# A change to a kernel

A Trainium2 kernel in raw Bass. Each change is traced through the code before it is run; then its result is given, and at the end why.

## The inputs

From the reference program:

~~~python
D_MODEL = 1024
BATCH = 1
SEQ = 512
DEPTH = 1
FOX_HEADS = 8
FOX_HEAD_DIM = 64
FOX_WIDTH = FOX_HEADS * FOX_HEAD_DIM
DIFF_HEADS = 4
DIFF_QK_DIM = 64
DIFF_V_DIM = 2 * DIFF_QK_DIM
DIFF_WIDTH = DIFF_HEADS * DIFF_V_DIM
BRANCH_WIDTH = 512
N_BRANCHES = 2
BLOCK_Q = 128
ROPE_THETA = 10000.0
NORM_EPS = 1e-6
SUBLN_EPS = 1e-5
SPLIT_SIZES = [
    FOX_WIDTH,
    FOX_WIDTH,
    FOX_WIDTH,
    FOX_HEADS,
    FOX_WIDTH,
    DIFF_HEADS * 2 * DIFF_QK_DIM,
    DIFF_HEADS * 2 * DIFF_QK_DIM,
    DIFF_WIDTH,
    DIFF_WIDTH,
    N_BRANCHES * D_MODEL,
]
N_IN = sum(SPLIT_SIZES)
SPLIT_POINTS = [int(v) for v in np.cumsum(SPLIT_SIZES)[:-1]]
MEM_LEN = 256
A_HEADS = 8
A_HEAD_DIM = 64
A_WIDTH = A_HEADS * A_HEAD_DIM
MOBA_BLOCK = 256
MOBA_TOPK = 3
Q_BLOCK = 128
G_HEADS = 4
G_WIDTH = D_MODEL - A_WIDTH
G_HEAD_V = G_WIDTH // G_HEADS
G_KEY_WIDTH = G_WIDTH // 2
G_HEAD_K = G_KEY_WIDTH // G_HEADS
G_GATE_RANK = 16
G_GATE_NORM = 16.0
G_CHUNK = 64
X_HEADS = 4
def setup_inputs(seed=0):
    out = dict(first_inputs(seed))
    for name, value in second_inputs(seed + 1).items():
        if name != "x":
            out[name + "_2"] = value
    return out
def setup_inputs(seed=0):
    import zlib
    import numpy as np
    out = dict(_drawn_inputs(seed))
    spreads = {}
    factors = {'b_gate_2': 3.925,
     'g_norm_2': 4.151,
     'norm_xattn_2': 8.0,
     'norm_mem_2': 8.0,
     'norm_mlp_2': 6.568}
    for name, (base, spread) in spreads.items():
        noise = np.random.default_rng([zlib.crc32(name.encode()), seed]).standard_normal(out[name].shape)
        drawn = base * np.exp(spread * noise) if base else spread * noise
        out[name] = __import__('jax').numpy.asarray(drawn.astype(out[name].dtype))
    for name, factor in factors.items():
        out[name] = (out[name] * factor).astype(out[name].dtype)
    return out
~~~

## The kernel

This version passes the check below. Parts that the changes do not touch are left out, as marked.

~~~python
from contextlib import ExitStack
import math
import numpy as np
import concourse.bass as bass
from concourse import mybir
F32 = mybir.dt.float32
F32R = mybir.dt.float32r
BF16 = mybir.dt.bfloat16
I32 = mybir.dt.int32
ALU = mybir.AluOpType
ACT = mybir.ActivationFunctionType
AX = mybir.AxisListType.X
P = 128
T = 512
NT = T // P
D = 1024
KT = D // P
MEM = 256
HD = 64
FF_CHUNKS = 4
# ... lines 21 to 30 left out
HALF = 1024
# ... lines 32 to 35 left out
class Plan:
# ... lines 37 to 42 left out
    def half(self, name, n=1, raw=True):
# ... lines 44 to 59 left out
    def t_halves(self, name, kind, n=1):
        for _ in range(n):
            self.group(name, kind)
            self.half(name)
# ... lines 64 to 115 left out
        self.unit, self.group, self.part, self.place = unit, group, part, place
def filling_at(attention, m):
    place = 0
# ... lines 119 to 135 left out
    return fill, head
BEHIND_LEVEL = [("ka2", 0), ("rg", 0), ("ka2", 1), ("rg", 1), ("rg", 2), ("rg", 3)]
BY_TILES = [(0, 0), (0, 1), (1, 0), (1, 1), (0, 2), (0, 3), (1, 2), (1, 3)]
# ... lines 139 to 148 stand in the diff
def make_plan():
    p = Plan()
    p.m_quarters("va", "AD")
    p.t_halves("fa", "D")
    p.t_halves("qa", "AD", 2)
    p.t_halves("ka", "AD", 2)
    p.attention("fox_pv", "AD", 32, 1, "fox")
    p.t_halves("qb", "AD", 4)
    p.t_halves("kb", "AD", 4)
    p.m_quarters("vb", "AD")
    p.attention("diff_pv", "A", 16, 1, "diff")
    p.t_halves("zb", "A")
    for _ in range(4):
        p.t_halves("gates", "A", 4)
# ... lines 163 to 169 left out
    p.t_halves("kg", "A")
    p.group("gup", "D", 2)
    p.group("bias", "D")
    p.t_halves("kg", "A")
    p.m_quarters("vg", "A")
    p.t_halves("qa2", "AD", 2)
    for name, _ in BEHIND_LEVEL:
        p.t_halves(name, "A" if name == "rg" else "AD")
    p.m_quarters("va2", "AD")
    p.attention("moba_pv", "AD", 32, 1, "moba")
    p.m_products("out2", "D", 2)
    p.t_halves("kx", "AD", 8)
    p.m_quarters("vx", "AD", 2, tiles=2)
    p.t_halves("xq", "AD", 4)
# ... lines 184 to 190 stand in the diff
S0 = {"fox": 0, "diff": 32, "moba": 64, "x": 96}
R0 = {"norm1": 0, "fox": 8, "diff": 40, "mix": 56, "moba": 64, "mem": 96, "nx": 100, "x": 108, "nmlp": 124}
H0 = {"norm1": 0, "mix": 4, "mem": 8, "nx": 10, "nmlp": 14}
# ... lines 194 to 197 left out
    half = HD // 2
# ... lines 199 to 212 left out
    def __init__(self, half=0, step=0, act=0, dve=0):
        self.half, self.step, self.act, self.dve = half, step, act, dve
HERE = Offsets()
def gate_offsets(i):
    return Offsets(half=i * 12, step=i * 16, act=i * 8, dve=i * 8)
def two_blocks_kernel(nc, a, out):
# ... lines 219 to 230 left out
    G, K_, ST, AN, DN = PLAN.groups, PLAN.kind, PLAN.group_step, PLAN.act_n, PLAN.dve_n
    U, LAST, RAW, OF_RAW = PLAN.halves, PLAN.half_last_step, PLAN.raw_of, PLAN.half_of_raw
    with ExitStack() as ctx:
# ... lines 234 to 246 left out
        def sem(name):
            return ctx.enter_context(nc.semaphore(name))
# ... lines 249 to 251 left out
        B = {}
        act8 = [P, KT, T]
        B |= region(
            [("h_hi", act8, F32R), ("h_lo", act8, F32R)],
            [("yg_hi", [P, 4, T], F32R), ("yg_lo", [P, 4, T], F32R), ("x_acc", [P, NT, D], F32)],
            [("junk3", [P, T], BF16), ("gain3", [P, D], F32)])
        B |= region(
            [("q_st", act8, F32R), ("k_hh", act8, F32R), ("k_l", act8, F32R),
             ("v_hl", [P, NT, 2 * T], F32R), ("z_b", [P, 4, T], F32)],
            [("y_hi", act8, F32R), ("y_lo", act8, F32R), ("m_hi", act8, F32R), ("m_lo", act8, F32R)],
# ... lines 262 to 264 left out
            [("pad_g", [P, 12 * T], F32), ("g_q", [P, 2, T], F32), ("g_k", [P, 2, T], F32), ("g_b", [P, 2, T], F32),
             ("g_d", [P, 2, 2, T], F32), ("g_z", [P, 2, 2, T], F32), ("g_qe", [P, 2, T], F32),
             ("g_v", [P, NT, T], F32), ("g_mask", [P, len(LEVELS) + 1, P], I32)],
# ... lines 268 to 274 stand in the diff
            [("pt_hi", [P, 2, PT_COLS], F32R), ("pt_lo", [P, 2, PT_COLS], F32R), ("p0", [P, P_COLS], F32),
             ("px", [P, P_COLS + 2 * T], F32)],
            [("x_m", [P, NT, D], F32), ("h_m", [P, 2, D], F32), ("y_m", [P, NT, D], F32)],
# ... lines 278 to 318 left out
        lin = ctx.enter_context(nc.psum_tensor("lin", [P, 4, T], F32))
# ... lines 320 to 327 left out
        lin_step = sem("lin_step")
        act_evac = sem("act_evac")
        dve_evac = sem("dve_evac")
# ... lines 331 to 396 left out
        ge_done = sem("ge_done")
        gz_done = sem("gz_done")
        mem_in_s = sem("mem_in_s")
# ... lines 400 to 410 stand in the diff
            return ap.bitcast(F32)
        def blocks(buf, slot, i):
            base = buf[:, slot, P * i:P * i + P]
# ... lines 414 to 454 left out
        def split_done(engine, u, off=HERE):
            engine.wait_ge(w_lo_s, u + 1 + off.half)
        def slot_free(engine, u, off=None):
            if u >= SLOTS:
                engine.wait_ge(lin_step, LAST[u - SLOTS] + (off or HERE).step)
        assert gate_offsets(1).half % SLOTS == 0
        def w_raw_of(u):
# ... lines 462 to 467 stand in the diff
        def down_step(it, n, part=1):
            if n == len(DOWN) - 1:
                return LAST[down_half(it, n, 1)] - 1 + part
            return LAST[down_half(it, n, part)]
        def u_block(row, col):
            return B["u_raw"][:, 4 * col:4 * col + 4, 256 * row:256 * row + 256]
        def down_bank(name, tile):
            g0 = G["mlp"][0]
            return {"z": sc[:, tile, :], "q": tr[:, tile, :], "r": lin[:, (g0 + tile) % 4, :],
                    "v": lin[:, (g0 + 2 + tile) % 4, :]}[name]
        block = ctx.enter_context(nc.Block())
        @block.sync
        def _(sp):
            def load_half(u, src, off=None):
# ... lines 482 to 484 left out
                if off is not None:
                    sp.sem_inc(w_slot_free, 1)
                k, n = src.shape[1], src.shape[2]
                dst = w_raw_of(u)[:, :].rearrange("p (k n) -> p k n", k=k)
                sp.dma_start(dst, src).then_inc(w_loaded[r % 2], 16)
            for t in range(NT):
                sp.dma_start(B["x_m"][:, t, :], x_in[:, t, :]).then_inc(x_in_s[t], 16)
            for u in range(2):
                load_half(u, source(*PLAN.half_name[u]))
            for n, name in enumerate(("lambda_q1", "lambda_k1", "lambda_q2", "lambda_k2")):
                sp.dma_start(B["lam_v"][:, n, :], a[name][0:1, :].partition_broadcast(P)).then_inc(small_in2, 16)
            with nc.allow_non_contiguous_dma(reason="one column of a few hundred bytes each"):
                sp.dma_start(b_forget[0:8, :], column("b_forget")).then_inc(small_in, 16)
                sp.dma_start(g_subln[:, :], column("g_subln")).then_inc(small_in, 16)
                sp.dma_start(b_gate[:, :], a["b_gate_2"].rearrange("l (t p) -> p (l t)", p=P)).then_inc(small_in, 16)
                sp.dma_start(g_gain[:, :], column("g_norm_2")).then_inc(small_in, 16)
            sp.dma_start(rp_table[0:32, :], a["rp_table_2"]).then_inc(small_in, 16)
            for u in range(2, U["gates"][0]):
                load_half(u, source(*PLAN.half_name[u]))
            with sp.Fori(0, 2) as i:
# ... lines 505 to 510 left out
            for u in range(U["out1"][0], U["mlp"][0]):
                load_half(u, source(*PLAN.half_name[u]))
            def load_down(it, place, part):
                if it == 0:
# ... lines 515 to 523 stand in the diff
                    .then_inc(wd_loaded[2 * place + part], 16)
# ... lines 525 to 534 stand in the diff
            sp.wait_ge(out_done, 16 * NT)
            sp.wait_ge(x1_parked, 16 * NT)
            sp.wait_ge(beta_out, 32)
        @block.gpsimd
        def _(pool):
            own = [0]
            def link(ins):
                own[0] += 1
                ins.then_inc(pool_self, 1)
# ... lines 544 to 548 left out
            def normalise(v, s, p):
                pool.wait_ge(s_rec, v + 1)
                pool.tensor_scalar(p, p, rden[:, s:s + 1], 1.0, ALU.mult, ALU.mult).then_inc(s_norm, 1)
# ... lines 552 to 579 left out
            def keys_of(name, n, c):
                pool.wait_ge(act_evac, AN[G[name][c]])
# ... lines 582 to 592 left out
            for c in range(8):
                pool.wait_ge(act_evac, AN[G["qb"][0] + c])
# ... lines 595 to 597 left out
                pool.tensor_tensor(t_b, t_b, B["rope_s"][:, :], ALU.mult).then_inc(rot_mul, 1)
# ... lines 599 to 621 left out
            for h in range(4):
                ins = pool.memset(diagonal(B["g_a"], h), 0.0)
            ins.then_inc(gla_const, 1)
# ... lines 625 to 634 left out
            for t in range(NT):
                root(N0["nx"] + t)
            for m in range(16):
# ... lines 638 to 678 stand in the diff
        def _(pe):
            def bank(g, cols=T):
                return lin[:, g % 4, 0:cols]
            def claim(g, off=HERE):
# ... lines 683 to 685 left out
                if "D" in K_[k]:
                    pe.wait_ge(dve_evac, DN[k] + off.dve)
                else:
                    pe.wait_ge(act_evac, AN[k] + off.act)
# ... lines 690 to 732 left out
            def gate_group(u, g, first, off):
                if first is not None:
                    pe.wait_ge(act_evac, AN[g - 4] + off.act)
                    pe.wait_ge(dve_evac, DN[G["gates"][0] - 1] - 3 + first + off.dve)
# ... lines 737 to 833 left out
            def heads_ready(q, k, h, place):
                pe.wait_ge(dve_evac, max(DN[G[q][h // 2]], DN[G[k][h // 2]]))
# ... lines 836 to 841 left out
            def stacked_values(g, g_v, r, h, values):
                claim(g)
                pe.wait_ge(dve_evac, DN[g_v])
# ... lines 845 to 852 left out
            def attention(name, tiles, scores, turn, values):
                for m in range(tiles + 5):
# ... lines 855 to 859 left out
                    if at is not None:
# ... lines 861 to 865 left out
                        elif phase == "xo_a":
                            if at.place == 4:
                                pe.wait_ge(dve_evac, DN[G["x_pv"][3]])
# ... lines 869 to 909 left out
            pe.wait_ge(dve_evac, DN[G["vb"][3]])
# ... lines 911 to 946 left out
            pe.wait_ge(act_evac, AN[G["glr"][0]])
# ... lines 948 to 1051 left out
            def x_scores(m):
                h, i = m // 4, m % 4
                s = S0["x"] + m
                if i == 0:
                    pe.wait_ge(dve_evac, DN[G["xq"][2 * h + 1]])
# ... lines 1057 to 1066 left out
            def x_values(h):
                pe.wait_ge(tr_lo, R0["x"] + 4 * h + 4)
                for dv in range(2):
                    g = G["x_pv"][2 * h + dv]
                    claim(g)
                    for j in range(2):
                        c = slice(256 * h + P * dv, 256 * h + P * dv + P)
                        k = slice(T * j, T * j + T)
                        mm = three(bank(g), B["xv_hi"][:, j, c], B["xv_lo"][:, j, c], B["xpt_hi"][:, h % 2, k],
# ... lines 1076 to 1078 left out
            pe.wait_ge(dve_evac, DN[G["x_pv"][7]])
# ... lines 1080 to 1083 left out
            def mlp_down(it):
                for n, product in enumerate(DOWN):
                    pe.wait_ge(u_lo_s, UP_SPLITS * it + product.splits)
                    if n == 0:
# ... lines 1088 to 1104 stand in the diff
                        for k in range(2):
                            f = 2 * part + k
                            mm = three(down_bank(product.banks, tile), B["u_hi"][:, product.side, f, c],
                                       B["u_lo"][:, product.side, f, c], wh[:, k, :], wl[:, k, :],
                                       f == 0, f == 3)
                        return mm
                    if n < len(DOWN) - 1:
                        for part in range(2):
                            split_done(pe, down_half(it, n, part))
# ... lines 1114 to 1116 left out
                    else:
                        for tile in range(2):
                            for part in range(2):
                                split_done(pe, down_half(it, n, part))
                                mm = part_of_tile(part, tile)
                            mm.then_inc(lin_step, 1)
            start_on_half("nmlp", lambda t: B["h_m3"][:, t - 2, :], [("mlp", n) for n in range(4)], (1, 2))
# ... lines 1124 to 1132 stand in the diff
        def _(act):
            own = [0]
            def link(ins):
                own[0] += 1
                ins.then_inc(act_self, 1)
# ... lines 1138 to 1140 left out
            def bank(g, cols=T):
                return lin[:, g % 4, 0:cols]
            def after_vector(g, off=HERE):
                act.wait_ge(dve_evac, DN[g] + off.dve)
# ... lines 1145 to 1152 left out
            def row(name):
                return a[name][0:1, :].partition_broadcast(P) if len(a[name].shape) == 2 else \
                    a[name].rearrange("(o d) -> o d", o=1).partition_broadcast(P)
            def square_sum(q, n, x, junk, half=0):
                if q > 0:
                    act.wait_ge(sq_done, q)
                act.activation(junk, x, ACT.Square, accum_out=sumsq[:, n, half:half + 1]).then_inc(sq_done, 1)
# ... lines 1160 to 1165 left out
            def q_hi(place, x, c, scale, heads=(0, 1)):
                for head in heads:
                    rows = slice(64 * head, 64 * head + 64)
                    ins = act.activation(queries(place, 2 * c + head)[rows], x[rows], ACT.Copy, scale=scale)
                return ins
            def k_hi(place, x, c, heads=(0, 1)):
                for head in heads:
                    rows = slice(64 * head, 64 * head + 64)
                    ins = act.activation(keys(place, 2 * c + head)[rows], x[rows], ACT.Copy)
# ... lines 1175 to 1205 left out
            def lower_half(g, tmp):
                act.activation(tmp, lin[64:128, g % 4, :], ACT.Copy).then_inc(act_evac, 1)
# ... lines 1208 to 1211 left out
            def copy_lin(g, out, scale=1.0):
                step(g)
                act.activation(out, bank(g), ACT.Copy, scale=scale).then_inc(act_evac, 1)
            def head_squares(y, sq):
                for h in range(4):
                    act.activation(sq(h), y[:, h, :], ACT.Square).then_inc(sq_t, 1)
# ... lines 1218 to 1224 left out
            def values_hi(name):
                for t in range(NT):
# ... lines 1227 to 1229 left out
                    act.activation(out, bank(g).rearrange("p (h d) -> p h d", h=8), ACT.Copy).then_inc(act_evac, 1)
# ... lines 1231 to 1251 left out
            act.wait_ge(dve_evac, DN[G["fa"][0]])
            soft_log(B["y_0"][0:8, 0, :], B["y_0"][0:8, 1, :], B["y_0"][0:8, 2, :], fa_ln)
            next_hi("fa", 0)
            def queries_hi(name, c):
                step(G[name][c])
                q_hi(place_of(name), bank(G[name][c]), c, HD ** -0.5).then_inc(act_evac, 1)
            def keys_hi(name, c):
                step(G[name][c])
                k_hi(place_of(name), bank(G[name][c]), c).then_inc(act_evac, 1)
# ... lines 1261 to 1289 left out
            def second_head_hi(names, k):
                g, c = G[names[k // 2]][2 + k % 2], 2 + k % 2
                place = place_of(names[0])
                ins = q_hi(place, bank(g), c, HD ** -0.5, (1,)) if k < 2 else k_hi(place, bank(g), c, (1,))
                ins.then_inc(act_evac, 1)
# ... lines 1295 to 1307 left out
            act.wait_ge(act_evac, AN[G["za"][3]])
# ... lines 1309 to 1311 left out
            def rope_hi_part(c):
                act.wait_ge(rope_done, c + 1)
                x = B["t_a"][:, c % 2, :]
                ins = q_hi(1, x, c, HD ** -0.5) if c < 4 else k_hi(1, x, c - 4)
                ins.then_inc(rope_hi, 1)
            for c in range(8):
# ... lines 1318 to 1321 left out
                for quarter in range(4):
                    rows = slice(32 * quarter, 32 * quarter + 32)
                    other = 32 * (quarter ^ 1)
                    ins = act.activation(B["t_b"][rows, c % 2, :], lin[other:other + 32, g % 4, :], ACT.Copy)
                ins.then_inc(act_evac, 1)
# ... lines 1327 to 1437 left out
            act.activation(B["g_lr"][0:16, :], lin[0:16, G["glr"][0] % 4, :], ACT.Copy).then_inc(act_evac, 1)
# ... lines 1439 to 1444 left out
            act.wait_ge(dve_evac, DN[G["gup"][1]])
# ... lines 1446 to 1493 left out
            act.wait_ge(act_evac, AN[G["rg"][3]])
# ... lines 1495 to 1497 left out
            for h in range(4):
                act.wait_ge(pv_done, h + 1)
                act.activation(B["g_d"][:, h // 2, h % 2, :], sum_bank(h), ACT.Square).then_inc(sq_t, 1)
# ... lines 1501 to 1552 left out
            for t in range(NT):
                for c in (2 * t, 2 * t + 1):
                    step(G["kx"][c])
                    act.activation(B["xk_hi"][:, c, :], bank(G["kx"][c], MEM), ACT.Copy).then_inc(act_evac, 1)
# ... lines 1557 to 1608 left out
            for t in range(2, 4):
                turned_tile_hi("nmlp", t, B["h_hi"])
            def down_hi(it, k):
                n, part = divmod(k, 2)
# ... lines 1613 to 1620 stand in the diff
                if k + 4 < OPS:
                    down_hi(it, k + 4)
                elif it + 1 < FF_CHUNKS:
                    split_hi(U["mlp"][8 * (it + 1) + k + 4 - OPS])
            def u_sum_hi(it, n, side, block):
                act.wait_ge(s_made, 4 * it + n + 1)
                act.activation(B["u_hi"][:, side, :, :], u_block(*block), ACT.Copy).then_inc(u_hi_s, 1)
            for it in range(FF_CHUNKS):
                for c in range(8):
                    g = G["mlp"][8 * it + c]
# ... lines 1631 to 1637 stand in the diff
                    else:
                        act.activation(B["u_hi"][:, A12:A22 + 1, c - 4, :], u.rearrange("p (r t) -> p r t", r=2),
                                       ACT.Copy).then_inc(u_hi_s, 1)
                        down_hi(it, c - 4)
                    if c == 5:
                        u_sum_hi(it, 0, S3, (0, 0))
# ... lines 1644 to 1659 stand in the diff
                x = B["x_res"][:, tile, T * half:T * half + T]
                squares[0] += 1
# ... lines 1662 to 1670 stand in the diff
        def _(dve):
            own = [0]
            def link(ins):
                own[0] += 1
                ins.then_inc(dve_self, 1)
# ... lines 1676 to 1683 left out
            def bank(g, cols=T):
                return lin[:, g % 4, 0:cols]
            def after_scalar(g, off=HERE):
                dve.wait_ge(act_evac, AN[g] + off.act)
            def variance(n, halves=1, done=var_done):
# ... lines 1689 to 1691 left out
                dve.tensor_scalar(var[:, n:n + 1], src, 1.0 / D, EPS, ALU.mult, ALU.add).then_inc(done, 1)
            def normed(name, t, out, x, gain, places=2):
# ... lines 1694 to 1697 left out
                dve.scalar_tensor_tensor(out, x, rstd[:, n:n + 1], gain, ALU.mult, ALU.mult).then_inc(h_ready, 1)
            def turned_tile_lo(name, t, hi, lo):
                for half in range(2):
# ... lines 1701 to 1703 left out
                    dve.tensor_tensor(lo[:, k, c], tr[:, r % 2, :].rearrange("p (b c) -> p b c", b=4),
                                      as_f32(hi[:, k, c]), ALU.subtract).then_inc(tr_lo, 1)
# ... lines 1706 to 1713 left out
            def k_lo(place, x, c):
                for head in range(2):
                    rows = slice(64 * head, 64 * head + 64)
                    ins = lo_part(keys_rest(place, 2 * c + head)[rows], x[rows], keys(place, 2 * c + head)[rows])
                return ins
            def queries_lo(name, c):
                after_scalar(G[name][c])
                q_lo(place_of(name), bank(G[name][c]), c, HD ** -0.5).then_inc(dve_evac, 1)
            def keys_lo(name, c):
                after_scalar(G[name][c])
                k_lo(place_of(name), bank(G[name][c]), c).then_inc(dve_evac, 1)
# ... lines 1725 to 1730 left out
            def probs_lo(r, m):
                h, i = m // 4, m % 4
                dve.wait_ge(tr_hi, r + 1)
                dve.tensor_tensor(blocks(B["pt_lo"], h % 2, i),
                                  tr[:, r % 2, 0:P * (i + 1)].rearrange("p (j c) -> p j c", c=P),
                                  as_f32(blocks(B["pt_hi"], h % 2, i)), ALU.subtract).then_inc(tr_lo, 1)
# ... lines 1737 to 1753 left out
            def stacked_out(name, tmp):
                def f(h):
                    g = G[name][h]
                    after_scalar(g)
                    dve.tensor_tensor(B["y_0"][64 * (h % 2):64 * (h % 2) + 64, h // 2, :], lin[0:64, g % 4, :],
                                      tmp[0:64, h % 2, :], ALU.add).then_inc(dve_evac, 1)
# ... lines 1760 to 1770 left out
            def values_lo(name):
                for t in range(NT):
# ... lines 1773 to 1775 left out
                    dve.tensor_tensor(v[:, :, 1, :], bank(g).rearrange("p (h d) -> p h d", h=8),
                                      as_f32(v[:, :, 0, :]), ALU.subtract).then_inc(dve_evac, 1)
            def head_norms(n, y, root, heads=range(4)):
                for h in heads:
                    dve.wait_ge(root_done, 4 * n + h + 1)
                    dve.tensor_tensor(y[:, h, :], y[:, h, :], root(h), ALU.mult).then_inc(y_norm, 1)
# ... lines 1782 to 1811 left out
            dve.tensor_reduce(lam_d[:, :], pairs[:, :, 0, :], AX, ALU.add).then_inc(lam_ready, 1)
# ... lines 1813 to 1821 left out
            dve.tensor_scalar(fx, lin[0:8, g % 4, :], b_forget[0:8, :], None, ALU.add).then_inc(dve_evac, 1)
# ... lines 1823 to 1845 left out
            dve.wait_ge(dve_evac, DN[G["fox_pv"][7]])
            dve.wait_ge(za_silu, 1)
            for c in range(4):
                y = B["y_0"][:, c, :]
                dve.tensor_tensor(y, y, B["y_1"][:, c, :], ALU.mult).then_inc(ya_gated, 1)
            dve.wait_ge(rope_in, 32)
            def rope_lo_part(c):
                dve.wait_ge(rope_hi, c + 1)
                x = B["t_a"][:, c % 2, :]
                ins = q_lo(1, x, c, HD ** -0.5) if c < 4 else k_lo(1, x, c - 4)
                ins.then_inc(rope_lo, 1)
            for c in range(8):
# ... lines 1858 to 1862 left out
                dve.tensor_tensor(x, bank(g), B["rope_c"][:, :], ALU.mult).then_inc(dve_evac, 1)
# ... lines 1864 to 2033 left out
            last = B["g_b"][:, :, P - 1:T:P].rearrange("p t (n o) -> p t n o", o=1)
            b4 = B["g_b"][:, :, :].rearrange("p t (n c) -> p t n c", c=P)
            for dt in range(2):
                ins = dve.tensor_tensor(B["g_d"][:, 0, dt, :].rearrange("p (n c) -> p n c", c=P),
# ... lines 2038 to 2045 left out
            for dt in range(2):
# ... lines 2047 to 2049 left out
                ins = dve.tensor_scalar(kx[:, 2, :], kd[:, P:2 * P], g_tail[:, dt, 2:3], None, ALU.mult)
            ins.then_inc(gz_done, 1)
# ... lines 2052 to 2097 left out
            def moba_fill(k):
# ... lines 2099 to 2106 left out
                dve.tensor_tensor(x, x, bank(G["out2g"][k - 4]), ALU.add).then_inc(dve_evac, 1)
# ... lines 2108 to 2129 left out
            def add_to_x(g, t, j, off=HERE):
                step(g, off)
                x = B["x_res"][:, t, T * j:T * j + T]
                dve.tensor_tensor(x, x, bank(g), ALU.add).then_inc(dve_evac, 1)
            def moba_part(n):
# ... lines 2135 to 2137 left out
                dve.tensor_tensor(B["x_res"][:, t, c], B["x_acc"][:, t, c], bank(g), ALU.add).then_inc(dve_evac, 1)
            dve.wait_ge(y_lo_s, 16)
            dve.wait_ge(dve_evac, DN[G["out2g"][7]])
# ... lines 2141 to 2158 left out
            for t in range(NT):
                for c in (2 * t, 2 * t + 1):
                    after_scalar(G["kx"][c])
                    lo_part(B["xk_lo"][:, c, :], bank(G["kx"][c], MEM), B["xk_hi"][:, c, :]).then_inc(dve_evac, 1)
# ... lines 2163 to 2166 left out
            for j in range(2):
                for q in range(3):
                    next_lo("vx", 4 * j + q)
                for t in range(2):
                    g, c = G["vx"][2 * j + t], slice(T * j, T * j + T)
                    after_scalar(g)
                    lo_part(B["xv_lo"][:, t, c], bank(g), B["xv_hi"][:, t, c]).then_inc(dve_evac, 1)
                next_lo("vx", 4 * j + 3)
            def x_queries_lo(c):
                g = G["xq"][c]
                after_scalar(g)
                lo_part(B["xq_lo"][:, c, :], bank(g), B["xq_hi"][:, c, :], (D // 4) ** -0.5).then_inc(dve_evac, 1)
# ... lines 2179 to 2181 left out
            def x_lo(m):
# ... lines 2183 to 2186 left out
                dve.tensor_tensor(lo, tr[:, r % 2, 0:MEM].rearrange("p (j c) -> p j c", j=2), as_f32(hi),
                                  ALU.subtract).then_inc(tr_lo, 1)
            def x_out_lo(h):
                for dv in range(2):
                    g = G["x_pv"][2 * h + dv]
                    after_scalar(g)
                    lo_part(B["h_lo"][:, 2 * h + dv, :], bank(g), B["h_hi"][:, 2 * h + dv, :]).then_inc(dve_evac, 1)
# ... lines 2194 to 2230 left out
            def down_lo(it, k):
                n, part = divmod(k, 2)
                u = down_half(it, n, part)
                dve.wait_ge(w_hi_s, u + 1)
                lo_part(w_lo[u % SLOTS][:, :], wd(DOWN[n].place, part), w_hi[u % SLOTS][:, :]).then_inc(w_lo_s, 1)
            def behind_down_lo(it, k):
                if k + 4 < OPS:
                    down_lo(it, k + 4)
                elif it + 1 < FF_CHUNKS:
                    split_lo(U["mlp"][8 * (it + 1) + k + 4 - OPS])
            def u_sum_lo(it, count, side, block):
                dve.wait_ge(u_hi_s, UP_SPLITS * it + count)
                lo_part(B["u_lo"][:, side, :, :], u_block(*block), B["u_hi"][:, side, :, :]).then_inc(u_lo_s, 1)
            def of_x(row, col):
# ... lines 2245 to 2262 stand in the diff
                        split_lo(U["mlp"][8 * it + c + 4])
                    else:
# ... lines 2265 to 2296 stand in the diff
                dve.scalar_tensor_tensor(x, x, rstd[:, r:r + 1], B["gain3"][:, :], ALU.mult, ALU.mult)\
                    .then_inc(final_ready, 1)
            dve.wait_ge(gain_in[5], 16)
# ... lines 2300 to 2323 left out
~~~

## The check

Each version is built for the chip and then run in the instruction-level simulator with its race detector on. The run must end, and the outputs must be finite and agree with the reference within bounds. A version can fail by a data race, a semaphore race, a deadlock, NaN or inf, wrong values, a read of memory that it has not written, or a refusal by the build. The simulator fills memory that was never written with NaN and refuses most reads of bytes that still belong to an earlier tile.

## Change 1, to the kernel above

~~~diff
--- before.py
+++ after.py
@@ -139,10 +139,11 @@
 class Product:
     def __init__(self, banks, side, splits, place):
         self.banks, self.side, self.splits, self.place = banks, side, splits, place
-A11, A12, A22, S1, S2, S3, S4 = range(7)
-B11, B12, B21, B22 = range(4)
+A11, A12, A22, S1, S2, S3 = range(6)
+S4 = A11
+B11, B12, B21, B22, T1 = range(5)
 DOWN = [Product("z", A11, 4, B11), Product("q", S3, 7, B12), Product("r", A12, 9, B21), Product("z", S2, 10, B11),
-        Product("v", A22, 9, B21), Product("z", S1, 11, B11), Product("q", S4, 12, B22)]
+        Product("v", A22, 9, B21), Product("z", S1, 11, T1), Product("q", S4, 12, B22)]
 OPS = 2 * len(DOWN)
 UP_SPLITS = 12
 FINAL_ORDER = [2, 3, 0, 1]
@@ -184,7 +185,7 @@
     p.attention("x_pv", "AD", 16, 2, "x")
     p.m_by_tiles("xo_b", "D")
     for _ in range(FF_CHUNKS):
-        p.t_halves("mlp", "AD", 8)
+        p.t_halves("mlp", "A", 8)
         p.seven_products("down")
     return p
 PLAN = make_plan()
@@ -268,7 +269,8 @@
             [("qk2", [P, 4, 3, 2, T], F32R), ("v_hl2", [P, NT, 2 * T], F32R), ("z_2", [P, 2, T], F32)],
             [("xq_hi", act8, F32R), ("xq_lo", act8, F32R), ("xk_hi", [P, KT, MEM], F32R),
              ("xk_lo", [P, KT, MEM], F32R), ("xv_hi", [P, 2, D], F32R), ("xv_lo", [P, 2, D], F32R)],
-            [("u_raw", act8, F32), ("u_hi", [P, 7, 4, 256], F32R), ("u_lo", [P, 7, 4, 256], F32R)],
+            [("u_raw", act8, F32), ("u_hi", [P, 6, 4, 256], F32R), ("u_lo", [P, 6, 4, 256], F32R),
+             ("wd_t1", [P, 2, HALF], F32)],
             [("pad_z", [P, 34 * T], F32), ("bias_b", [P, 4 * 256], F32R)])
         small = [P, T]
         B |= region(
@@ -400,11 +402,15 @@
         u_hi_s = sem("u_hi_s")
         u_lo_s = sem("u_lo_s")
         wd_loaded = [sem(f"wd_loaded{i}") for i in range(8)]
-        t_made = sem("t_made")
+        t1_made = sem("t1_made")
+        t2_made = [sem(f"t2_made{i}") for i in range(2)]
+        t3_made = [sem(f"t3_made{i}") for i in range(2)]
+        t4_made = [sem(f"t4_made{i}") for i in range(2)]
+        u_square = sem("u_square")
         s_made = sem("s_made")
         m1_copied = sem("m1_copied")
         down_read = sem("down_read")
-        x_added = sem("x_added")
+        late_added = sem("late_added")
         final_ready = sem("final_ready")
         out_done = sem("out_done")
         def as_f32(ap):
@@ -462,6 +468,8 @@
             return w_raw[RAW[u] % 2]
         def wd(place, part):
             i = 2 * place + part
+            if place == T1:
+                return B["wd_t1"][:, part, :]
             return B["wd_a"][:, i, :] if i < 2 else B["wd_b"][:, i - 2, :]
         def down_half(it, n, part):
             return U["down"][OPS * it + 2 * n + part]
@@ -515,9 +523,12 @@
                     sp.wait_ge(tr_done, R0["nmlp"] + 8)
                     sp.wait_ge(sq_done, Q0["nmlp"] + 4)
                 else:
-                    last = {B11: 5, B12: 1, B21: 4, B22: 6}[place]
+                    last = {B11: 3, B12: 1, B21: 4, B22: 6}[place]
                     split_done(sp, down_half(it - 1, last, part))
-                    sp.wait_ge(t_made, 8 * (it - 1) + 8)
+                    if place == B11:
+                        sp.wait_ge(t4_made[part], 16 * it)
+                    elif place == B12:
+                        sp.wait_ge(t2_made[part], 16 * it)
                 dst = wd(place, part).rearrange("p (k n) -> p k n", k=2)
                 row, col = divmod(place, 2)
                 sp.dma_start(dst, m_source(w_down, D * it + T * row + 256 * part, T * col))\
@@ -525,10 +536,12 @@
             for it in range(FF_CHUNKS):
                 for c in range(8):
                     load_half(U["mlp"][8 * it + c], t_source(w_up, it * D + P * c))
-                    if c >= 3:
-                        for place, part in {3: [(B12, 0)], 4: [(B22, 0), (B12, 1)], 5: [(B22, 1), (B11, 0)],
-                                            6: [(B11, 1), (B21, 0)], 7: [(B21, 1)]}[c]:
-                            load_down(it, place, part)
+                    blocks_behind = {3: [(B12, 0), (B11, 0)], 4: [(B22, 0), (B12, 1)], 5: [(B11, 1), (B22, 1)],
+                                     6: [(B21, 0)], 7: [(B21, 1)]} if it == 0 else \
+                        {0: [(B12, 0)], 1: [(B11, 0)], 2: [(B12, 1)], 3: [(B11, 1)], 4: [(B22, 0)], 5: [(B22, 1)],
+                         6: [(B21, 0)], 7: [(B21, 1)]}
+                    for place, part in blocks_behind.get(c, []):
+                        load_down(it, place, part)
             for n, t in enumerate(FINAL_ORDER):
                 sp.wait_ge(final_ready, n + 1)
                 sp.dma_start(x_out[:, t, :], B["x_res"][:, t, :]).then_inc(out_done, 16)
@@ -638,41 +651,19 @@
                 normalise(V0["x"] + m, S0["x"] + m, B["xp"][:, m % 4, :])
             for t in range(NT):
                 root(N0["nmlp"] + t)
-            def weights_sum(it, n, out, x, y, op):
+            for it in range(FF_CHUNKS):
                 for part in range(2):
-                    pool.tensor_tensor(wd(out, part), wd(x, part), wd(y, part), op).then_inc(t_made, 1)
-                    pool.wait_ge(t_made, 8 * it + 2 * n + part + 1)
-            def u_sum(it, n, out, x, y, op):
-                pool.tensor_tensor(u_block(*out), u_block(*x), u_block(*y), op).then_inc(s_made, 1)
-                pool.wait_ge(s_made, 4 * it + n + 1)
-            def add_partial(it, n, row, col, partial):
-                x = B["x_res"][:, 2 * row:2 * row + 2, T * col:T * col + T]
-                pool.tensor_tensor(x, x, B[partial][:, :, :], ALU.add).then_inc(x_added, 1)
-                pool.wait_ge(x_added, 4 * it + n + 1)
-            for it in range(FF_CHUNKS):
-                for place in (B22, B12):
-                    for part in range(2):
-                        pool.wait_ge(wd_loaded[2 * place + part], 16 * (it + 1))
-                weights_sum(it, 0, B12, B22, B12, ALU.subtract)
-                pool.wait_ge(u_lo_s, UP_SPLITS * it + 4)
-                u_sum(it, 0, (0, 0), (0, 0), (1, 0), ALU.subtract)
-                split_done(pool, down_half(it, 0, 1))
-                weights_sum(it, 1, B11, B12, B11, ALU.add)
-                pool.wait_ge(u_lo_s, UP_SPLITS * it + 9)
-                u_sum(it, 1, (1, 0), (1, 0), (1, 1), ALU.add)
-                u_sum(it, 2, (1, 1), (1, 1), (0, 0), ALU.subtract)
-                pool.wait_ge(m1_copied, 2 * it + 2)
-                add_partial(it, 0, 0, 0, "u2")
-                split_done(pool, down_half(it, 2, 1))
-                weights_sum(it, 2, B21, B21, B11, ALU.subtract)
-                u_sum(it, 3, (0, 1), (0, 1), (1, 1), ALU.subtract)
-                split_done(pool, down_half(it, 3, 1))
-                weights_sum(it, 3, B11, B22, B11, ALU.subtract)
-                pool.wait_ge(down_read, 14 * it + 6)
-                add_partial(it, 1, 1, 0, "u3")
-                add_partial(it, 2, 1, 1, "u3")
-                pool.wait_ge(down_read, 14 * it + 12)
-                add_partial(it, 3, 0, 1, "u2")
+                    pool.wait_ge(t1_made, 2 * it + part + 1)
+                    pool.wait_ge(wd_loaded[2 * B22 + part], 16 * (it + 1))
+                    pool.dma_start(wd(B12, part), wd(B22, part), accum_op=ALU.add).then_inc(t3_made[part], 16)
+                for part in range(2):
+                    pool.wait_ge(t3_made[part], 16 * (it + 1))
+                    split_done(pool, down_half(it, 0, part))
+                    pool.dma_start(wd(B11, part), wd(B12, part), accum_op=ALU.add).then_inc(t2_made[part], 16)
+                for part in range(2):
+                    pool.wait_ge(t2_made[part], 16 * (it + 1))
+                    split_done(pool, down_half(it, 2, part))
+                    pool.dma_start(wd(B21, part), wd(B11, part), accum_op=ALU.add).then_inc(t4_made[part], 16)
             for n in range(NT):
                 root(N0["final"] + n)
         @block.tensor
@@ -1088,17 +1079,18 @@
                         if it == 0:
                             pe.wait_ge(s_exp, S0["x"] + 16)
                         else:
-                            pe.wait_ge(down_read, 14 * (it - 1) + 12)
+                            pe.wait_ge(down_read, 16 * (it - 1) + 14)
                     elif n == 1 and it > 0:
-                        pe.wait_ge(down_read, 14 * it)
+                        pe.wait_ge(down_read, 16 * it)
                     elif n == 2:
-                        pe.wait_ge(dve_evac, DN[G["mlp"][8 * it + 7]])
+                        pe.wait_ge(act_evac, AN[G["mlp"][8 * it + 7]])
                     elif n == 3:
                         pe.wait_ge(m1_copied, 2 * it + 2)
+                        pe.wait_ge(down_read, 16 * it + 2)
                     elif n == 5:
-                        pe.wait_ge(down_read, 14 * it + 4)
+                        pe.wait_ge(down_read, 16 * it + 6)
                     elif n == 6:
-                        pe.wait_ge(down_read, 14 * it + 6)
+                        pe.wait_ge(down_read, 16 * it + 8)
                     def part_of_tile(part, tile):
                         wh, wl = slots(down_half(it, n, part), 2)
                         c = slice(P * tile, P * tile + P)
@@ -1124,9 +1116,9 @@
             for it in range(FF_CHUNKS):
                 for c in range(4 if it == 0 else 0, 8):
                     if it > 0 and c == 0:
-                        pe.wait_ge(down_read, 14 * (it - 1) + 2)
+                        pe.wait_ge(down_read, 16 * (it - 1) + 4)
                     if it > 0 and c == 2:
-                        pe.wait_ge(down_read, 14 * (it - 1) + 8)
+                        pe.wait_ge(down_read, 16 * (it - 1) + 10)
                     t_groups("mlp", 8 * it + c, 8 * it + c + 1, hh, hl)
                 mlp_down(it)
         @block.scalar
@@ -1613,8 +1605,10 @@
                 u, place = down_half(it, n, part), DOWN[n].place
                 if n in (0, 2, 6):
                     act.wait_ge(wd_loaded[2 * place + part], 16 * (it + 1))
+                elif n == 5:
+                    act.wait_ge(t1_made, 2 * it + part + 1)
                 else:
-                    act.wait_ge(t_made, 8 * it + 2 * {1: 0, 3: 1, 4: 2, 5: 3}[n] + part + 1)
+                    act.wait_ge({1: t3_made, 3: t2_made, 4: t4_made}[n][part], 16 * (it + 1))
                 slot_free(act, u)
                 act.activation(w_hi[u % SLOTS][:, :], wd(place, part), ACT.Copy).then_inc(w_hi_s, 1)
             def behind_down_hi(it, k):
@@ -1631,7 +1625,9 @@
                     u = B["u_raw"][:, c, :]
                     step(g)
                     act.activation(u, bank(g), ACT.Relu).then_inc(act_evac, 1)
-                    after_vector(g)
+                    act.wait_ge(act_evac, AN[g])
+                    act.activation(u, u, ACT.Square).then_inc(u_square, 1)
+                    act.wait_ge(u_square, 8 * it + c + 1)
                     if c < 4:
                         act.activation(B["u_hi"][:, A11, c, :], u[:, 0:256], ACT.Copy).then_inc(u_hi_s, 1)
                         split_hi(U["mlp"][8 * it + c + 4])
@@ -1644,16 +1640,15 @@
                 for k in range(OPS):
                     behind_down_hi(it, k)
                     if k == 1:
+                        if it > 0:
+                            act.wait_ge(late_added, it)
                         for tile in range(2):
                             act.wait_ge(lin_step, down_step(it, 0))
-                            if it > 0:
-                                act.wait_ge(x_added, 4 * it)
                             act.activation(B["u2"][:, tile, :], down_bank("z", tile), ACT.Copy).then_inc(m1_copied, 1)
+                        u_sum_hi(it, 2, S2, (1, 1))
                     elif k == 2:
-                        u_sum_hi(it, 2, S2, (1, 1))
+                        u_sum_hi(it, 1, S1, (1, 0))
                     elif k == 4:
-                        u_sum_hi(it, 1, S1, (1, 0))
-                    elif k == 6:
                         u_sum_hi(it, 3, S4, (0, 1))
             squares = [0]
             def final_square(tile, half):
@@ -1662,9 +1657,9 @@
                 square_sum(Q0["final"] + squares[0] - 1, N0["final"] + FINAL_ORDER.index(tile), x, B["junk3"][:, :], half)
             act.wait_ge(lin_step, ST[G["mlp"][8 * FF_CHUNKS - 1]])
             load(B["gain3"][:, :], row("norm_final_2"), gain_in[5])
-            last = 14 * (FF_CHUNKS - 1)
-            for tile, half, read in ((0, 0, 1), (1, 0, 2), (2, 0, 7), (3, 0, 8), (2, 1, 9), (3, 1, 10), (0, 1, 13),
-                                     (1, 1, 14)):
+            last = 16 * (FF_CHUNKS - 1)
+            for tile, half, read in ((0, 0, 3), (1, 0, 4), (2, 0, 9), (3, 0, 10), (2, 1, 11), (3, 1, 12), (0, 1, 15),
+                                     (1, 1, 16)):
                 act.wait_ge(down_read, last + read)
                 final_square(tile, half)
         @block.vector
@@ -2245,18 +2240,38 @@
                 return lambda tile: B["x_res"][:, 2 * row + tile, T * col:T * col + T]
             def partial(name):
                 return lambda tile: B[name][:, tile, :]
-            def add_down(it, n, out, x, read=0):
+            def add_down(it, n, out, x, read=0, op=ALU.add):
                 for tile in range(2):
                     dve.wait_ge(lin_step, down_step(it, n, tile if n == len(DOWN) - 1 else 1))
                     if read:
-                        dve.wait_ge(down_read, 14 * it + read + tile)
-                    dve.tensor_tensor(out(tile), x(tile), down_bank(DOWN[n].banks, tile), ALU.add)                        .then_inc(down_read, 1)
+                        dve.wait_ge(down_read, 16 * it + read + tile)
+                    dve.tensor_tensor(out(tile), x(tile), down_bank(DOWN[n].banks, tile), op).then_inc(down_read, 1)
+            def add_partial(it, row, col, name, op, read):
+                for tile in range(2):
+                    x = of_x(row, col)(tile)
+                    dve.wait_ge(down_read, 16 * it + read + tile)
+                    ins = dve.tensor_tensor(x, x, B[name][:, tile, :], op)
+                return ins
+            def late_partials(it, n):
+                if n == 0:
+                    add_partial(it, 1, 1, "u3", ALU.add, 7)
+                else:
+                    add_partial(it, 0, 1, "u2", ALU.subtract, 13).then_inc(late_added, 1)
+            def t1_sum(it, part):
+                dve.wait_ge(wd_loaded[2 * B11 + part], 16 * (it + 1))
+                dve.wait_ge(wd_loaded[2 * B12 + part], 16 * (it + 1))
+                if it > 0:
+                    split_done(dve, down_half(it - 1, 5, part))
+                dve.tensor_tensor(wd(T1, part), wd(B11, part), wd(B12, part), ALU.add).then_inc(t1_made, 1)
+            def u_sum(it, n, out, x, y, op):
+                dve.wait_ge(u_lo_s, UP_SPLITS * it + (5 if n == 0 else 9))
+                if n > 0:
+                    dve.wait_ge(s_made, 4 * it + n)
+                dve.tensor_tensor(u_block(*out), u_block(*x), u_block(*y), op).then_inc(s_made, 1)
             for it in range(FF_CHUNKS):
+                last = it == FF_CHUNKS - 1
                 for c in range(8):
-                    g = G["mlp"][8 * it + c]
                     u = B["u_raw"][:, c, :]
-                    after_scalar(g)
-                    dve.scalar_tensor_tensor(u, bank(g), 0.0, u, ALU.max, ALU.mult).then_inc(dve_evac, 1)
                     dve.wait_ge(u_hi_s, UP_SPLITS * it + c + 1 + (c >= 6))
                     if c < 4:
                         lo_part(B["u_lo"][:, A11, c, :], u[:, 0:256], B["u_hi"][:, A11, c, :]).then_inc(u_lo_s, 1)
@@ -2265,32 +2280,47 @@
                         lo_part(B["u_lo"][:, A12:A22 + 1, c - 4, :], u.rearrange("p (r t) -> p r t", r=2),
                                 B["u_hi"][:, A12:A22 + 1, c - 4, :]).then_inc(u_lo_s, 1)
                         down_lo(it, c - 4)
-                    if c == 5:
+                    if c in ((2, 4) if it == 0 else (1, 2)):
+                        t1_sum(it, (c - 1) // 2 if it == 0 else c - 1)
+                    if it > 0 and c in (3, 5):
+                        late_partials(it - 1, c // 5)
+                    if c == 4:
+                        u_sum(it, 0, (0, 0), (0, 0), (1, 0), ALU.add)
+                    elif c == 5:
                         u_sum_lo(it, 7, S3, (0, 0))
+                    elif c == 7:
+                        u_sum(it, 1, (1, 0), (1, 0), (1, 1), ALU.subtract)
+                        u_sum(it, 2, (1, 1), (0, 0), (1, 1), ALU.subtract)
                 for k in range(OPS):
-                    if k == 5:
-                        dve.wait_ge(x_added, 4 * it + 1)
-                        add_down(it, 2, of_x(0, 0), of_x(0, 0))
+                    if k == 4:
+                        add_down(it, 0, of_x(0, 0), of_x(0, 0))
+                    elif k == 6:
+                        add_down(it, 2, of_x(0, 0), of_x(0, 0), 1)
                     elif k == 7:
-                        add_down(it, 3, partial("u2"), partial("u2"))
-                        add_down(it, 1, partial("u3"), partial("u2"), 3)
+                        add_down(it, 3, partial("u2"), partial("u2"), op=ALU.subtract)
+                        add_down(it, 1, partial("u3"), partial("u2"), 5)
                     elif k == 9:
-                        dve.wait_ge(x_added, 4 * it + 2)
                         add_down(it, 4, of_x(1, 0), of_x(1, 0))
                     elif k == 11:
-                        dve.wait_ge(x_added, 4 * it + 3)
                         add_down(it, 5, of_x(1, 1), of_x(1, 1))
                         add_down(it, 5, partial("u2"), partial("u2"))
                     elif k == 13:
-                        dve.wait_ge(x_added, 4 * it + 4)
-                        add_down(it, 6, of_x(0, 1), of_x(0, 1))
+                        add_down(it, 6, of_x(0, 1), of_x(0, 1), op=ALU.subtract)
                     behind_down_lo(it, k)
-                    if k == 2:
+                    if k == 1:
+                        u_sum(it, 3, (0, 1), (1, 1), (0, 1), ALU.subtract)
+                    elif k == 2:
                         u_sum_lo(it, 10, S2, (1, 1))
-                    elif k == 4:
+                    elif k == 3:
                         u_sum_lo(it, 11, S1, (1, 0))
-                    elif k == 6:
+                    elif k == 5:
                         u_sum_lo(it, 12, S4, (0, 1))
+                    elif k == 7:
+                        add_partial(it, 1, 0, "u3", ALU.subtract, 7)
+                    if last and k == 8:
+                        late_partials(it, 0)
+                    elif last and k == 11:
+                        late_partials(it, 1)
             def final_norm(n):
                 r, x = N0["final"] + n, B["x_res"][:, FINAL_ORDER[n], :]
                 dve.wait_ge(rstd_done, r + 1)
~~~

### Trace

**Step 1. Hunks in order.**
- `Product`/`DOWN`: `S4 = A11` shares a slot in `u_hi`/`u_lo`; a new weight place `T1` feeds product 5.
- Plan: `mlp` groups change from "AD" to "A", so bank claims go by `act_evac`.
- Buffers: `u_hi`, `u_lo` go from 7 to 6 slots; `wd_t1` is added.
- Semaphores: `t1_made`, `t2_made`, `t3_made`, `t4_made`, `u_square` and `late_added` replace `t_made` and `x_added`.
- `wd()`: T1 branch. `load_down`: new waits and a new load order.
- Pool: the sums on Pool go; six accumulating DMAs per `it` take their place.
- PE: `down_read` counts use 16 per `it`, not 14.
- Act: Square moves here; new waits for weights; the sum splits move.
- Final squares: new read counts.
- DVE: `add_down` gains `op`; `add_partial`, `late_partials`, `t1_sum`, `u_sum` are new; the k schedule changes.

**Step 2. Space.** `u_hi` and `u_lo` each lose 4·256·4 = 4096 bytes, together 8192. `wd_t1` takes 2·1024·4 = 8192. The layout's total is unchanged.

**Step 3. Is the algebra still right?** Weights: T1 = B11+B12, T3 = B12+B22, T2 = B11+B12+B22, T4 = B21+T2. Activations: S3 = A11+A21, S1 = A21−A22, S2 = S3−A22, S4 = S2−A12. With B12, B21, A12 and A21 negated, these are Winograd's sums, with S1, T1 and S2 of opposite sign. Then u2 = M1−M6, u3 = u2+M7, C11 = M1+M2, C21 = M4−u3, C22 = u3+M5, C12 = −(u2+M5)−M3. The code's `op` arguments give exactly those signs. Values agree.

**Step 4. Slot A11 reused for S4.** Act writes S4 at k==4, after k==1 waited `lin_step` for product 0, the last reader of A11. The next `it` rewrites A11 behind `step(g)`, whose matmul follows product 6 on PE. Closed.

**Step 5. `u_raw` sums.** u_sum 0 waits `u_lo_s` 12it+5; sums 1 and 2 wait 9 and `s_made` 4it+1, 4it+2; sum 3 waits 4it+3. Sum 1 takes raw A22 before sum 2 overwrites it. Act's reads are covered by DVE's `u_hi_s` waits. The split counts run 7, 8, 9 (S3, c6, c7), then S2 10, S1 11, S4 12, matching `DOWN`.

**Step 6. `down_read` counts.** Increments within an `it`: k4 product 0 → 1,2; k6 product 2 → 3,4; k7 product 3 → 5,6 and product 1 → 7,8; k9 product 4 → 9,10; k11 product 5 → 11,12 and 13,14; k13 product 6 → 15,16. PE waits +2 (n=3), +6 (n=5), +8 (n=6), previous +14 (n=0), previous +16 (n=1), previous +4 and +10 (mlp c=0, 2). Each names the reader of its bank.

**Step 7. Can Act's m1 copy and DVE's product 0 add read the z bank together?** DVE at k=2 waits `u_hi_s` +10, which Act raises after the copies in its FIFO. The add comes at k=4. No PSUM collision.

**Step 8. Weight DMAs.** t3 waits `t1_made` and the B22 load. t2 waits t3 and `split_done` of product 0. t4 waits t2 and `split_done` of product 2, which implies that B21 was loaded. Reloads wait: B12 on `t2_made` 16it, B11 on `t4_made` 16it, and each place on its last split. Each part has its own semaphore, so two DMAs in flight do not share one. Accumulation is issued from GpSimd, as the Trainium skill's DMA page requires. For a deadlock at it=0: t1 part 1 (c=4) needs loads behind half 5, whose raw slot needs only half 3 split. At it=1, (B12,0) needs t2 of it=0, which rests on product 0's split. No cycle in the printed lines.

**Step 9. `u2` rewritten by Act.** `act.wait_ge(late_added, it)` follows the last reader, `late_partials(it-1, 1)`. Ordered.

**Step 10. `x_res` updates on DVE, late ones across iterations.** `late_partials(it-1,0)` reads x(1,1) written by the adds that raised 11,12, but waits only 7 and 8. Does something else order it? DVE at c=3 has waited `u_hi_s` for c=3; that needs PE group 3, which needs half 3's `w_lo_s`, raised by DVE at k=13 after those adds. Ordered through PE and Act. The same chain covers x(0,1) at c=5.

**Step 11. `x_res` within one iteration.** At k==7: `add_partial(it, 1, 0, "u3", ALU.subtract, 7)` writes x(1,0) tiles 0 and 1. Its returned instruction gets no increment. At k==9: `add_down(it, 4, of_x(1, 0), of_x(1, 0))` reads and rewrites the same bytes with `read=0`, so it waits only for `lin_step` of product 4. What does product 4 need? `u_lo_s` 9 and the low splits of halves 8 and 9, made by DVE at k=4 and 5. All precede k==7. Between the two stands `down_lo(it,12)`; its wait on `w_hi_s` leads to Act, then to wd loads and `lin_step` through `slot_free`. Even product 6 on PE asks only for `down_read` +8, raised before the partial. Its `w_lo_s` increment comes after the partial, but nobody whom DVE waits on before k==9 needs that count. No path from the write to the read exists, at it=0, a middle trip or it=3.

**Step 12. Does DVE program order suffice?** The Trainium skill's VectorE page says the drain between Vector instructions does not make a same-engine read-after-write safe. It also says that one intervening operation removed the stale read on silicon, and `down_lo` intervenes. That is a measurement; a detector that orders by semaphore would still see two unordered accesses. The passing code treats self-waits as needed: `square_sum` waits `sq_done` merely to reuse junk, and the removed Pool code waited `x_added` after each add. The removed `dve.wait_ge(x_added, 4 * it + 2)` was the wait before this very add.

**Step 13. Other instances.** In the last `it`, `late_partials(3,0)` at k==8 writes x(1,1), and product 5's add at k==11 has no wait past it; product 5 needs splits from k=6 and 7. `late_partials(3,1)` at k==11 against product 6's add at k==13 is alike: product 6's splits come from k=8 and 9. In contrast, `add_down(it, 2, ...)` has an explicit self-wait on 1 and 2.

**Step 14. Weighing.** Algebra, space, banks, DMA ordering and progress close. The x(1,0) read-modify-write at k==7 and k==9 has no semaphore on any schedule and is met at it=0. The forecast is a data race on `x_res`. The remaining doubt is whether the detector accepts in-order Vector execution with an operation between.

Verdict before the run: it fails with a data race (chance of passing: 17 in 100).

### Result

The version failed with a data race.

~~~text
RaceCondition: Single-core race (core 0)
READ(x_res) without proper synchronization with prior op WRITE(x_res) which is DVE instruction #918, but this READ is only synchronized with DVE instructions through #916.
Prior Instruction I-11900 : DVE TensorTensor wait:S[down_read]>=7 out=[dt.float32@x_res_set+2048:[[4096, 128], [1, 512]]] in=[dt.float32@x_res_set+2048:[[4096, 128], [1, 512]], dt.float32@u3_set:[[1024, 128], [1, 512]]] op=AluOpType.subtract 
Current Instruction I-11906 : DVE TensorTensor wait:S[lin_step]>=223 out=[dt.float32@x_res_set+2048:[[4096, 128], [1, 512]]] in=[dt.float32@x_res_set+2048:[[4096, 128], [1, 512]], dt.float32@lin_set+1536:[[2048, 128], [1, 512]]] op=AluOpType.add  update:S[down_read]++1
~~~

## Trying a fix

Step 11 found it: I-11900, DVE #918, is tile 0 of `add_partial(it, 1, 0, ...)` at `down_read` 7; I-11906 is product 4's add at `lin_step` 223, synchronized only through #916. Every partial add must count on `late_added`; step 13's two adds need waits too.

~~~diff
--- before.py
+++ after.py
@@ -1642,5 +1642,5 @@
                     if k == 1:
                         if it > 0:
-                            act.wait_ge(late_added, it)
+                            act.wait_ge(late_added, 6 * it)
                         for tile in range(2):
                             act.wait_ge(lin_step, down_step(it, 0))
@@ -2251,11 +2251,10 @@
                     x = of_x(row, col)(tile)
                     dve.wait_ge(down_read, 16 * it + read + tile)
-                    ins = dve.tensor_tensor(x, x, B[name][:, tile, :], op)
-                return ins
+                    dve.tensor_tensor(x, x, B[name][:, tile, :], op).then_inc(late_added, 1)
             def late_partials(it, n):
                 if n == 0:
                     add_partial(it, 1, 1, "u3", ALU.add, 7)
                 else:
-                    add_partial(it, 0, 1, "u2", ALU.subtract, 13).then_inc(late_added, 1)
+                    add_partial(it, 0, 1, "u2", ALU.subtract, 13)
             def t1_sum(it, part):
                 dve.wait_ge(wd_loaded[2 * B11 + part], 16 * (it + 1))
@@ -2301,9 +2300,14 @@
                         add_down(it, 1, partial("u3"), partial("u2"), 5)
                     elif k == 9:
+                        dve.wait_ge(late_added, 6 * it + 2)
                         add_down(it, 4, of_x(1, 0), of_x(1, 0))
                     elif k == 11:
+                        if last:
+                            dve.wait_ge(late_added, 6 * it + 4)
                         add_down(it, 5, of_x(1, 1), of_x(1, 1))
                         add_down(it, 5, partial("u2"), partial("u2"))
                     elif k == 13:
+                        if last:
+                            dve.wait_ge(late_added, 6 * it + 6)
                         add_down(it, 6, of_x(0, 1), of_x(0, 1), op=ALU.subtract)
                     behind_down_lo(it, k)
~~~

Each `it` now raises `late_added` six times: two at k 7, two per late partial. Product 4 waits for 6it+2; in the last trip products 5 and 6 wait for 6it+4 and 6it+6, all raised earlier on DVE, so no deadlock. Act's 6it still marks the last `u2` reader. Earlier late adds are covered by product 4's wait. The remaining risk is a fault hidden in later trips, such as the weight DMAs. Chance of passing: 77 in 100.

The patched version passed the check.

The pass shows that the counted waits order the partial adds before the next updates of those bytes; the version was not run on a chip. The patch cures the fault and keeps the whole change. Tile 0's add now also waits for tile 1's partial. Not every partial had to count: the message orders Vector instructions "through" a number, so a count raised by tile 1's partial would cover tile 0's too (not run). The two waits in the last trip were not tested alone, so the run does not prove each one needed.

## Why change 1 failed

The message shows the rule for a read after a write: with no explicit drain between, a Vector instruction that reads what an earlier Vector instruction wrote is ordered by a semaphore count that covers the write, waited for directly or through other engines, not by program order.

In the kernel before the change, Pool made this sum and waited for `x_added` after it, and DVE waited for `x_added` at 4·it+2 before product 4's add. The change moved the sum to DVE and removed both waits.

On a chip, tile 1's partial and `down_lo(it, 12)` stand between the two. The VectorE page of the Trainium skill says the drain alone is no fence, yet reports that one intervening DVE operation removed the measured stale read. Harm is therefore unlikely by measurement, not guaranteed; not run.

The trace in hindsight. The forecast was right, and step 11 decided it. Step 12's doubt, whether the checker accepts in-order Vector execution with an operation between, is settled: it does not. The failing run stopped before step 13's two further pairs in the last trip; the patched version closes them with waits for 6·it+4 and 6·it+6. Step 10's indirect chain recounts: half 3 is split at k=13, after the adds. The patched version leaves `late_partials` with its waits from 7 and 13 and passed, which bears that chain out. The counts in steps 5, 6 and 8 hold as well.

To carry over. When writes move from another engine onto the Vector engine, which next reads or updates the same bytes, check that this next access waits, directly or through a traced chain, for a count raised by the write or by a Vector compute instruction after it, or that an explicit drain of the Vector engine stands between; the checker does not accept Vector program order.
